# A change to a kernel

A Trainium2 kernel in raw Bass. Each change is traced through the code before it is run; then its result is given, and at the end why.

## The inputs

From the reference program:

~~~python
D_MODEL = 1024
BATCH = 1
SEQ = 2048
DEPTH = 1
CHUNK = 64
Q_BLOCK = 128
MIX_WIDTH = D_MODEL
DIFF_WIDTH = MIX_WIDTH // 2
HGRN_WIDTH = MIX_WIDTH - DIFF_WIDTH
DIFF_HEAD_DIM = 64
DIFF_HEADS = DIFF_WIDTH // (2 * DIFF_HEAD_DIM)
HGRN_EXPAND = 128
HGRN_HEADS = HGRN_WIDTH // HGRN_EXPAND
HGRN_DK = HGRN_EXPAND
HGRN_DV = HGRN_WIDTH // HGRN_HEADS
D_FF = ((8 * D_MODEL + 3 * 256 - 1) // (3 * 256)) * 256
NORM_EPS = 1e-6
IN_WIDTHS = (
    2 * DIFF_HEADS * DIFF_HEAD_DIM,
    2 * DIFF_HEADS * DIFF_HEAD_DIM,
    DIFF_HEADS * 2 * DIFF_HEAD_DIM,
    HGRN_HEADS * HGRN_DK,
    HGRN_HEADS * HGRN_DK,
    HGRN_HEADS * HGRN_DV,
    HGRN_HEADS * HGRN_DV,
)
D_IN = sum(IN_WIDTHS)
SPLIT_POINTS = tuple(int(v) for v in np.cumsum(IN_WIDTHS)[:-1])
kernel_name = "hymba_diffattn_hgrn2_trunk"
_drawn_inputs = setup_inputs
def setup_inputs(seed: int = 0) -> dict:
    key = jax.random.key(seed)
    ks = jax.random.split(key, 17)
    def normal(k, shape, scale):
        return jax.random.normal(k, shape, jnp.float32) * scale
    return {
        "x": normal(ks[0], (BATCH, SEQ, D_MODEL), 1.0),
        "attn_norm_g": 1.0 + normal(ks[1], (DEPTH, D_MODEL), 0.02),
        "w_in": normal(ks[2], (DEPTH, D_MODEL, D_IN), D_MODEL ** -0.5),
        "q_norm_g": 1.0 + normal(ks[3], (DEPTH, DIFF_HEAD_DIM), 0.02),
        "k_norm_g": 1.0 + normal(ks[4], (DEPTH, DIFF_HEAD_DIM), 0.02),
        "lambda_q1": normal(ks[5], (DEPTH, DIFF_HEAD_DIM), 0.1),
        "lambda_k1": normal(ks[6], (DEPTH, DIFF_HEAD_DIM), 0.1),
        "lambda_q2": normal(ks[7], (DEPTH, DIFF_HEAD_DIM), 0.1),
        "lambda_k2": normal(ks[8], (DEPTH, DIFF_HEAD_DIM), 0.1),
        "subln_g": 1.0 + normal(ks[9], (DEPTH, 2 * DIFF_HEAD_DIM), 0.02),
        "lower_bounds": normal(ks[10], (DEPTH, HGRN_HEADS * HGRN_DK), 0.1),
        "hgrn_norm_g": 1.0 + normal(ks[11], (DEPTH, HGRN_DV), 0.02),
        "w_out": normal(ks[12], (DEPTH, MIX_WIDTH, D_MODEL), MIX_WIDTH ** -0.5),
        "ffn_norm_g": 1.0 + normal(ks[13], (DEPTH, D_MODEL), 0.02),
        "w_gate": normal(ks[14], (DEPTH, D_MODEL, D_FF), D_MODEL ** -0.5),
        "w_up": normal(ks[15], (DEPTH, D_MODEL, D_FF), D_MODEL ** -0.5),
        "w_down": normal(ks[16], (DEPTH, D_FF, D_MODEL), D_FF ** -0.5),
    }
def setup_inputs(seed=0):
    import zlib
    import numpy as np
    out = dict(_drawn_inputs(seed))
    spreads = {}
    factors = {'q_norm_g': 4.432,
     'k_norm_g': 5.52,
     'lambda_q1': 8.0,
     'lambda_k2': 2.952,
     'subln_g': 4.934,
     'hgrn_norm_g': 6.869,
     'ffn_norm_g': 4.325}
    for name, (base, spread) in spreads.items():
        noise = np.random.default_rng([zlib.crc32(name.encode()), seed]).standard_normal(out[name].shape)
        drawn = base * np.exp(spread * noise) if base else spread * noise
        out[name] = __import__('jax').numpy.asarray(drawn.astype(out[name].dtype))
    for name, factor in factors.items():
        out[name] = (out[name] * factor).astype(out[name].dtype)
    return out
~~~

## The kernel

This version passes the check below. Parts that the changes do not touch are left out, as marked.

~~~python
import math
from contextlib import ExitStack
import concourse.bass as bass
from concourse import mybir
P = 128
D = 1024
SEQ = 2048
DH = 64
HEADS = 4
W = 512
D_FF = 2816
EPS = 1e-6
LINE = 512
LAM_INIT = 0.8 - 0.6
TB = 512
BLOCKS = SEQ // TB
SUB = TB // P
HGRN_LEVELS = P.bit_length() - 1
KS = D // P
UC = 256
UT = UC // P
HALF_SLABS = KS // 2
FS = D_FF // P
OPERANDS = 7
AT_B11, AT_T2, AT_T4, AT_T3, AT_T1, AT_B21, AT_B22 = range(OPERANDS)
AT_A11, AT_S2, AT_A22, AT_S3, AT_S1, AT_A12, AT_S4, AT_A21 = range(OPERANDS + 1)
FF_A11, FF_A12, FF_S2, FF_S3, FF_A22, FF_S1, FF_S4 = range(OPERANDS)
# ... lines 28 to 32 left out
class Count:
    def __init__(self, sem, credit=0):
        self.sem, self.credit = sem, credit
    def wait(self, eng, value):
        eng.wait_ge(self.sem, value + self.credit)
class Alloc:
    used = 0
    def __init__(self, nc, ctx, prefix):
        self.nc, self.ctx, self.prefix = nc, ctx, prefix
    def place(self, name, shape, dt):
        size = -(-math.prod(shape[1:]) * (1 if dt == mybir.dt.uint8 else 4) // 32) * 32
        Alloc.used += size
        self.ctx.callback(Alloc.free, size)
        return self.ctx.enter_context(self.nc.sbuf_tensor(f"{self.prefix}_{name}", shape, dt))
    @staticmethod
    def free(size):
        Alloc.used -= size
    def sb(self, name, shape, dt=F32):
        gap = -Alloc.used % LINE
        if gap and math.prod(shape[1:]) * 4 >= LINE:
            self.place(f"{name}_gap", [P, gap // 4], F32)
        return self.place(name, shape, dt)
    def bank(self, name):
        return self.ctx.enter_context(self.nc.psum_tensor(f"{self.prefix}_{name}", [P, 512], F32))
    def sem(self, name):
        return self.ctx.enter_context(self.nc.semaphore(f"{self.prefix}_{name}"))
def make_constants(nc, ident, pair_sel, ones, eps):
    with ExitStack() as ctx:
# ... lines 61 to 71 left out
        def _(dve):
# ... lines 73 to 76 left out
            for m in range(2):
                part = slice(m * DH, (m + 1) * DH)
                nc.vector.memset(pair_sel[part, m:m + 1], 1.0)
def make_level_masks(nc, pool, masks, work, made):
# ... lines 81 to 83 left out
    for m in range(masks.shape[1]):
# ... lines 85 to 88 left out
        view = work[:].rearrange("p (a n j) -> p a n j", a=chunks, j=j)
# ... lines 90 to 97 left out
def load_quadrants(sp, source, pair, dst, sem):
    view = source.rearrange("(s p) n -> p s n", p=P)
    for at, k, f in ((AT_A21, 0, 1), (AT_A22, 1, 1), (AT_A11, 0, 0), (AT_A12, 1, 0)):
        col = (2 * pair + f) * P
        sp.dma_start(dst[:, at], view[:, k * HALF_SLABS:(k + 1) * HALF_SLABS, col:col + P]).then_inc(sem, 16)
def sum_quadrants(nc, pool, f, made, done):
    nc.gpsimd.tensor_tensor(f[:, AT_S1], f[:, AT_A21], f[:, AT_A22], ALU.add).then_inc(made, 1)
    nc.gpsimd.tensor_tensor(f[:, AT_S3], f[:, AT_A11], f[:, AT_A21], ALU.subtract).then_inc(made, 1)
    pool.wait_ge(made, done + 1)
# ... lines 107 to 112 stand in the diff
    def __init__(self, a, landed, shared, lent):
        self.k_in, self.q_in, self.rf_in, self.rqk_in, self.small_in = landed
        self.shared, self.lent = shared, lent
        queries = lent[:, 1, :].rearrange("p (w m n) -> p w m n", w=2, m=2)
        self.q_hl, self.q_lh = queries[:, 0], queries[:, 1]
        self.v = lent[:, 0, :].bitcast(F32).rearrange("p (t n) -> p t n", n=P)
        self.k = a.sb("k", [P, 2, TB], F32R)
        self.rf = a.sb("rf", [P, HEADS, TB])
        self.lams = a.sb("lams", [P, 4, DH])
# ... lines 122 to 127 stand in the diff
    for tile, names in ((q_hl, ("qk_hi", "qk_lo")), (q_lh, ("qk_lo", "qk_hi"))):
        for part, name in zip((slice(0, DH), slice(DH, P)), names):
            sp.dma_start(tile[part].bitcast(F32), head_rows(mid[name], h, 0, tokens)).then_inc(sem, 16)
def load_keys(sp, mid, h, tokens, dst, sem):
    for part, name in ((slice(0, DH), "qk_hi"), (slice(DH, P), "qk_lo")):
        sp.dma_start(dst[part].bitcast(F32), head_rows(mid[name], h, W, tokens)).then_inc(sem, 16)
def load_features(sp, scratch, b, dst, sem):
    sp.dma_start(dst, scratch[:, b * TB:(b + 1) * TB].rearrange("(h p) n -> p h n", p=P)).then_inc(sem, 16)
def project(nc, x, attn_g, w_in, q_g, k_g, ident, pair_sel, eps, out, masks, early, lambdas, subln_g, hgrn_g, w_out,
            out_operands):
    KH = KS // 2
    Q, K, V, HQ, HF, HI, HG = range(7)
    ORDER = (Q, K, HF, HQ, HG, HI, V)
    UNITS = 2 * len(ORDER)
    TOTAL = BLOCKS * UNITS
    GROUPS = BLOCKS * len(ORDER)
    SQUARE_UNIT, SCALE_UNIT = 4, 6
    FIRST_PIECE = 8
    SLABS = {8: (0, 1, 2), 10: (3, 4, 5), 12: (6, 7)}
# ... lines 147 to 151 left out
    with ExitStack() as ctx:
# ... lines 153 to 164 left out
        w_raw = [a.sb(f"w_raw{b}", [P, KH, W]) for b in range(2)]
        w_hi = [a.sb(f"w_hi{b}", [P, KH, W], F32R) for b in range(2)]
        w_lo = [a.sb(f"w_lo{b}", [P, KH, W], F32R) for b in range(2)]
# ... lines 168 to 174 left out
        prod = [a.bank(f"prod{t}") for t in range(SUB)]
# ... lines 176 to 188 left out
        w_hi_made = a.sem("w_hi_made")
        w_lo_made = a.sem("w_lo_made")
# ... lines 191 to 213 left out
        stored = [a.sem(f"stored{b}") for b in range(2)]
# ... lines 215 to 234 left out
        def _(sp):
            def load_x(nb, t):
                sp.dma_start(x_tok[:, t, :], x[nb * TB + t * P:nb * TB + (t + 1) * P, :]).then_inc(x_in[t], 16)
            def load_w(n):
                g, half = divmod(n % UNITS, 2)
                src = w_view[:, half * KH:(half + 1) * KH, ORDER[g] * W:(ORDER[g] + 1) * W]
                sp.dma_start(w_raw[n % 2][:], src).then_inc(w_in_sem[n % 2], 16)
# ... lines 242 to 334 left out
            def split_w(n):
                act.wait_ge(w_in_sem[n % 2], 16 * (n // 2 + 1))
                if n >= 2 and n % 2 == 0:
                    act.wait_ge(half_done, n // 2)
                elif n >= 2:
                    act.wait_ge(tile_done, n // 2 * SUB)
                nc.scalar.activation(w_hi[n % 2][:], w_raw[n % 2][:], ACT.Copy).then_inc(w_hi_made, 1)
# ... lines 342 to 427 left out
            def split_w(n):
                dve.wait_ge(w_hi_made, n + 1)
                nc.vector.tensor_tensor(w_lo[n % 2][:], w_raw[n % 2][:], w_hi[n % 2][:].bitcast(F32), ALU.subtract).then_inc(w_lo_made, 1)
# ... lines 431 to 577 left out
def mix_tokens(nc, mid, ident, eps, mask, mix, early, out_operands, first_full, first_full_in, first_b, first_b_in):
    C = P
    LEVELS = HGRN_LEVELS
    CH = TB // C
    HALF = HEADS // 2
    HC = HALF * CH
    RUN = C // 2
# ... lines 585 to 595 left out
    GROUP = 512 // P
# ... lines 597 to 599 left out
    STAGES = 3
    CHUNKS = SEQ // 512 + HEADS
    TURNS = SEQ // 512
    FIRST_CHUNK_STEP = 3
# ... lines 604 to 610 left out
    runs, at = {}, 0
# ... lines 612 to 658 left out
        first = 2 * (j - FIRST_CHUNK_STEP)
# ... lines 660 to 671 left out
    with ExitStack() as ctx:
# ... lines 673 to 699 left out
        ring = ctx.enter_context(nc.psum_tensor("att_ring", [P, RING * 512], F32))
# ... lines 701 to 705 left out
        whole = [None] + [r.sb(f"whole{m}", [P, HEADS * TB >> m]) for m in range(1, LEVELS + 1)]
# ... lines 707 to 742 left out
        stored = [a.sem(f"stored{b}") for b in range(STAGES)]
# ... lines 744 to 1120 left out
        def _(pe):
# ... lines 1122 to 1161 left out
            def turn_chunk(h, c):
# ... lines 1163 to 1170 left out
                for t in range(GROUP):
                    src = o_all[h % 2][:, c * GROUP + t, :] if c < TURNS else ro[:, t, (c - TURNS) * C:(c - TURNS + 1) * C]
                    last = pe.transpose(turned[slot % 2][:, t * P:(t + 1) * P], src, ident[:])
                last.then_inc(slot_turned, 1)
            def fill(h, n):
# ... lines 1176 to 1187 left out
                elif kind == "level":
# ... lines 1189 to 1191 left out
                    for hc in range(HC):
# ... lines 1193 to 1195 left out
                        dst = out[:, hc * RUN:(hc + 1) * RUN].rearrange("p (n j) -> p n j", j=1 << at)
# ... lines 1197 to 1218 left out
            for s in range(TOTAL + 2):
# ... lines 1220 to 1248 left out
                        weigh(s - 1, g)
                    if g + 2 in groups:
                        turn(s - 1, g + 2)
# ... lines 1252 to 1258 stand in the diff
    GROUPS = OUT_GROUPS + 2 * PER_HALF
    STARTS = (0, OUT_GROUPS, OUT_GROUPS + PER_HALF)
    ENDS = (*STARTS[1:], GROUPS)
    PER_TURN = OUT_GROUPS // 2
    X, Y, Z, V = range(4)
    BANK_OF = (X, Y, Z, Y, V, X, V)
    TILE21, TILE11, TILE22, TILE12 = range(4)
# ... lines 1266 to 1279 stand in the diff
        rms = a.sb("rms", [P, 2 * OUT_GROUPS])
        rrms = a.sb("rrms", [P, 2 * OUT_GROUPS])
        x_tok = silu[:].rearrange("p (f t) n -> p f (t n)", f=2)
        h_tok = ff_sum[:].rearrange("p (f t) n -> p f (t n)", f=2)
        quads = results[1][:].rearrange("p (k f) (s n) -> p k f s n", k=2, n=P)
# ... lines 1285 to 1287 left out
        full_in = [first_full_in, a.sem("full_in")]
        b_in = [*first_b_in, *(a.sem(f"b_in{i}") for i in range(len(first_b), OPERANDS))]
# ... lines 1290 to 1293 left out
        a_lo_made = a.sem("a_lo_made")
        b_hi_made = a.sem("b_hi_made")
        b_lo_made = a.sem("b_lo_made")
        prod_done = a.sem("prod_done")
# ... lines 1298 to 1309 left out
        h_scaled = a.sem("h_scaled")
        slab_turned = a.sem("slab_turned")
        slab_read = a.sem("slab_read")
# ... lines 1313 to 1321 stand in the diff
        def opens_set(g):
            return g in STARTS
        def closes_set(g):
# ... lines 1325 to 1327 left out
        def ups_before(g):
            return max(0, g - OUT_GROUPS) // 2
# ... lines 1330 to 1333 left out
        def c21(g):
            return results[place_of(g)][:, 0, :]
        def c12(g):
            return results[place_of(g)][:, 1, :]
        def c22(g):
            return results[place_of(g)][:, 2, :]
        def ff11():
            return results[1][:, 3, :]
# ... lines 1342 to 1350 left out
        def _(sp):
# ... lines 1352 to 1377 left out
            def operand_of(p, at):
                half, t = divmod(p, PER_TURN)
                return operands[half, at][:, t * HALF_SLABS * P:(t + 1) * HALF_SLABS * P]
            def store_quads(p):
                sp.wait_ge(slab_read, 2 * HALF_SLABS * (p + 1))
                for at, k, f in ((AT_B22, 1, 1), (AT_B21, 1, 0), (AT_B11, 0, 0)):
                    sp.dma_start(operand_of(p, at), results[1][:, 2 * k + f, :]).then_inc(quads_stored, 16)
            def store_t(p, first, end):
                for n in range(first, end):
                    at, src = ((AT_T3, t3[:]), (AT_T1, results[1][:, 1, :]), (AT_T2, results[1][:, 3, :]), (AT_T4, results[1][:, 2, :]))[n]
                    sp.wait_ge(t_made, 4 * p + n + 1)
                    sp.dma_start(operand_of(p, at), src).then_inc(t_stored, 16)
            def ff_place(g, at):
                half, q = divmod(g - OUT_GROUPS, PER_HALF)
                return ff[at][:, half * PER_TURN:(half + 1) * PER_TURN, q // 2, :]
            def store(g, tile):
                src = ff11() if tile == TILE11 else result(g, tile)
                at = {TILE11: FF_A11, TILE21: FF_A12, TILE22: FF_A22}[tile]
                sp.wait_ge(used, 4 * g + tile + 1)
# ... lines 1397 to 1404 stand in the diff
            load_x(0)
            sp.dma_start(g_col[:], ffn_g.rearrange("(s p) -> p s", p=P), allow_slow_non_contiguous=True).then_inc(gains_in, 16)
            for g in range(GROUPS):
                p = turns(g)
                for pos in range(OPERANDS):
# ... lines 1410 to 1422 left out
                    if pos == 1 and p is not None:
                        if g < OUT_GROUPS:
                            load_x(g)
                        if not closes_set(g):
                            load_a(g + 2)
                    if pos == (4 if g < OUT_GROUPS else 5) and p is not None:
# ... lines 1429 to 1434 stand in the diff
                    store(g, TILE11)
# ... lines 1436 to 1445 stand in the diff
                pool.wait_ge(full_in[g % 2], 64 * (g // 2 + 1))
                sum_quadrants(nc, pool, full[g % 2], sums_made, 4 * (g - 1))
            def differences(p):
                b11, b12, b21, b22 = (results[1][:, n, :] for n in range(4))
                pool.wait_ge(slab_read, 2 * HALF_SLABS * (p + 1))
                if p:
                    pool.wait_ge(t_stored, 16 * 4 * p)
                nc.gpsimd.tensor_tensor(t3[:], b22, b12, ALU.subtract).then_inc(t_made, 1)
                pool.wait_ge(t_made, 4 * p + 1)
                nc.gpsimd.tensor_tensor(b12, b12, b11, ALU.subtract).then_inc(t_made, 1)
                pool.wait_ge(t_made, 4 * p + 2)
                pool.wait_ge(quads_stored, 16 * 3 * (p + 1))
                nc.gpsimd.tensor_tensor(b22, b22, b12, ALU.subtract).then_inc(t_made, 1)
                pool.wait_ge(t_made, 4 * p + 3)
# ... lines 1460 to 1476 stand in the diff
                if g + 1 < GROUPS:
                    sums(g + 1)
                if turns(g) is not None:
# ... lines 1480 to 1486 stand in the diff
                first, end, sums, after = ((0, 2, 3, 2), (2, 4, 3, 4), (4, 7, 4, 7))[batch]
                if g:
                    act.wait_ge(sums_made, 4 * (g - 1) + sums)
                    act.wait_ge(prod_done, OPERANDS * (g - 1) + after)
                nc.scalar.activation(a_hi[:, first:end], full[g % 2][:, first:end], ACT.Copy).then_inc(a_hi_made, 1)
            def high_b(n, i):
                act.wait_ge(b_in[i], 16 * (n + 1))
                nc.scalar.activation(b_hi[i][:], b_lo[i].bitcast(F32), ACT.Copy).then_inc(b_hi_made, 1)
            def sigmoid(g, tile):
                if tile == TILE11:
                    act.wait_ge(prod_done, OPERANDS * g + 6)
# ... lines 1498 to 1529 left out
            def read_slab(p, s):
# ... lines 1531 to 1534 left out
                src = turned[s % 2][:].rearrange("p (k f n) -> p k f n", k=2, n=P)
# ... lines 1536 to 1543 left out
            for g in range(GROUPS):
                p = turns(g)
                for pos in range(OPERANDS):
# ... lines 1547 to 1574 left out
                    if g >= OUT_GROUPS and not is_up(g):
# ... lines 1576 to 1578 left out
                        if pos == 6:
                            sigmoid(g, TILE22)
                    if pos == 6 and 0 < g < OUT_GROUPS:
                        root(g, 1, TILE22)
                    if closes_set(g) and pos >= OPERANDS - EARLY:
                        high_b(set_of(g) + 1, pos - (OPERANDS - EARLY))
# ... lines 1585 to 1590 stand in the diff
                first, end = ((0, 2), (2, 4), (4, 7))[batch]
                dve.wait_ge(a_hi_made, 3 * g + batch + 1)
                nc.vector.tensor_tensor(a_lo[:, first:end], full[g % 2][:, first:end], a_hi[:, first:end].bitcast(F32),
                                        ALU.subtract).then_inc(a_lo_made, 1)
            def low_b(n, i):
                dve.wait_ge(b_hi_made, OPERANDS * n + i + 1)
                nc.vector.tensor_tensor(b_lo[i], b_lo[i].bitcast(F32), b_hi[i][:].bitcast(F32), ALU.subtract).then_inc(b_lo_made, 1)
            def use(g, tile):
                if tile == TILE11:
                    dve.wait_ge(prod_done, OPERANDS * g + 6)
                else:
                    dve.wait_ge({TILE12: c12_made, TILE21: c21_made, TILE22: c22_made}[tile], g + 1)
                if g < OUT_GROUPS:
                    f, t = PLACE[tile]
                    dst = x_tok[:, f, t * TB:(t + 1) * TB]
# ... lines 1606 to 1610 left out
                else:
# ... lines 1612 to 1615 left out
                    dst = ff11() if tile == TILE11 else result(g, tile)
# ... lines 1617 to 1636 left out
            def make_c22(g):
                dve.wait_ge(prod_done, OPERANDS * g + 5)
                dve.wait_ge(c21_made, g + 1)
                nc.vector.tensor_tensor(c22(g), v_bank[:], c22(g), ALU.add).then_inc(c22_made, 1)
            def make_c12(g):
                dve.wait_ge(prod_done, OPERANDS * g + 7)
                dve.wait_ge(u2_made, g + 1)
                nc.vector.tensor_tensor(c12(g), v_bank[:], c12(g), ALU.add).then_inc(c12_made, 1)
            def invert(p, f):
                n, done = 2 * p + f, 2 * p + 2 - f
                dve.wait_ge(rms_made, done)
                nc.vector.reciprocal(rrms[:, n:n + 1], rms[:, n:n + 1]).then_inc(rrms_made, 1)
# ... lines 1649 to 1654 stand in the diff
            low(0, 1)
            low_b(0, 2)
            for g in range(GROUPS):
                p = turns(g)
                for pos in range(OPERANDS):
# ... lines 1660 to 1680 left out
                        if pos == 1:
                            low(g, 2)
                    if pos == 2 and not opens_set(g) and g + 1 < GROUPS:
# ... lines 1684 to 1689 stand in the diff
                        use(g, TILE21)
                    if pos == 6 and g:
                        use(g, TILE11)
                        use(g, TILE22)
                    if closes_set(g) and pos >= OPERANDS - EARLY:
# ... lines 1695 to 1701 left out
        def _(pe):
# ... lines 1703 to 1717 left out
            for g in range(GROUPS):
                n, p = set_of(g), turns(g)
                banks = (x_bank[g % 2], y_bank, z_bank, v_bank)
                for pos in range(OPERANDS):
                    dst = banks[BANK_OF[pos]][:].rearrange("p (t n) -> p t n", n=P)
                    opens = pos in (0, 1, 2, 4)
# ... lines 1724 to 1741 left out
                    for s in range(HALF_SLABS):
                        hi, lo = right(b_hi[pos][:], n, s), right(b_lo[pos], n, s)
                        pe.matmul(dst, a_hi[:, pos, s, :], hi, start=opens and s == 0, stop=False, skip_group_check=True)
                        pe.matmul(dst, a_hi[:, pos, s, :], lo, start=False, stop=False, skip_group_check=True)
                        last = pe.matmul(dst, a_lo[:, pos, s, :], hi, start=False, stop=s == HALF_SLABS - 1, skip_group_check=True)
                    last.then_inc(prod_done, 1)
                    if p is not None and pos in turned_after(g):
# ... lines 1749 to 1755 stand in the diff
    B11, B21, T2, T3, T4, T1, B22 = range(OPERANDS)
    STEPS = OPERANDS * PAIRS
# ... lines 1758 to 1788 stand in the diff
        evicted = a.sem("evicted")
        block = ctx.enter_context(nc.Block())
        w_view = w_down.rearrange("(s j p) n -> p s j n", j=2, p=P)
        left, right = slice(0, COLS), slice(COLS, D)
        LIES = {B11: (0, left), B21: (1, left), T2: (1, right), T3: (1, right), T4: (1, right), T1: (0, right), B22: (1, right)}
        SUMS = {B11: 0, B21: 0, T2: 2, T3: 1, T4: 3, T1: 1, B22: 0}
# ... lines 1795 to 1800 left out
        def out_place(n):
            o, q = divmod(n, PAIRS)
            row, col = ENDS[o]
            first = (2 * q + row) * P
# ... lines 1805 to 1813 left out
        def _(sp):
            def load_w(i):
                o, k = divmod(i, SLABS)
                if i >= RAWS:
                    sp.wait_ge(w_lo_made, i - RAWS + 1)
                j, cols = {B11: (0, left), B21: (1, left), T2: (slice(0, 2), slice(0, D)), T3: (slice(0, 2), right),
                           T4: (slice(0, 2), slice(0, D)), T1: (0, slice(0, D)), B22: (1, right)}[o]
                sp.dma_start(w_raw[i % RAWS][:, j, cols], w_view[:, k, j, cols]).then_inc(w_in[i % RAWS], 16)
            def load_f(n):
                o, q = divmod(n, PAIRS)
                for c, part in enumerate(PARTS):
                    if n >= 2:
                        sp.wait_ge(f_lo_made, len(PARTS) * (n - 2) + c + 1)
                    sp.dma_start(f_raw[n % 2][:, part, :], ff[o][:, q, part, :]).then_inc(f_in[n % 2 * len(PARTS) + c], 16)
            def load_x(n):
                rows, cols = out_place(n)
                e = out_index(n)
                if e >= OUTS:
                    sp.wait_ge(stored[e % OUTS], 16 * (e // OUTS))
                sp.dma_start(x_tile[e % OUTS][:], x_mid[rows, cols]).then_inc(x_in[e % OUTS], 16)
            def store(n):
                rows, cols = out_place(n)
# ... lines 1836 to 1850 stand in the diff
                    load_x(n + 1)
                for i in pieces_at(n + 2):
                    load_w(i)
# ... lines 1854 to 1857 left out
            for b in range(OUTS):
                sp.wait_ge(stored[b], 16 * len(range(b, len(ENDS) * PAIRS, OUTS)))
        @block.gpsimd
        def _(pool):
            def sums(i):
# ... lines 1863 to 1865 left out
                done = sums_through(i) - SUMS[o]
                if SUMS[o]:
                    pool.wait_ge(w_in[i % RAWS], 16 * (i // RAWS + 1))
                if o == T3:
                    nc.gpsimd.tensor_tensor(b22, b22, b12, ALU.subtract).then_inc(w_summed, 1)
                if o in (T1, T2, T4):
                    nc.gpsimd.tensor_tensor(b12, b12, b11, ALU.subtract).then_inc(w_summed, 1)
                if o == T4:
                    nc.gpsimd.tensor_tensor(b22, b22, b21, ALU.subtract).then_inc(w_summed, 1)
# ... lines 1875 to 1880 stand in the diff
        def _(act):
            def split_w(i):
                o, k = divmod(i, SLABS)
                if SUMS[o]:
                    act.wait_ge(w_summed, sums_through(i))
                else:
                    act.wait_ge(w_in[i % RAWS], 16 * (i // RAWS + 1))
# ... lines 1888 to 1894 stand in the diff
                    if n >= 2:
                        act.wait_ge(tile_done, n - 1)
# ... lines 1897 to 1905 stand in the diff
                if n + 1 < STEPS:
                    split_f(n + 1)
                if 1 <= n <= PAIRS:
                    copy_first(n - 1)
                for i in pieces_at(n):
                    split_w(i)
        @block.vector
        def _(dve):
            def split_w(i):
# ... lines 1915 to 1921 stand in the diff
                    dve.wait_ge(f_hi_made, len(PARTS) * n + c + 1)
                    nc.vector.tensor_tensor(f_lo[n % 2][:, part, :], f_raw[n % 2][:, part, :],
                                            f_hi[n % 2][:, part, :].bitcast(F32), ALU.subtract).then_inc(f_lo_made, 1)
            def add_kept(n):
                o, q = divmod(n, PAIRS)
                e = out_index(n)
# ... lines 1928 to 1934 stand in the diff
                    return
# ... lines 1936 to 1942 stand in the diff
                        dve.wait_ge(x_added, x_adds_before(n) + 1)
# ... lines 1944 to 1955 stand in the diff
                o, q = divmod(n, PAIRS)
                if n:
                    evict(n - 1)
# ... lines 1959 to 1966 left out
        def _(pe):
            for n in range(STEPS):
                o, q = divmod(n, PAIRS)
                hi, lo, wh, wl, dst = f_hi[n % 2], f_lo[n % 2], w_hi[o % 2], w_lo[o % 2], prod[q][:]
                if o == B21:
                    pe.wait_ge(first_copied, q + 1)
                elif o:
                    pe.wait_ge(evicted, n - 2 * PAIRS + 1)
                opens, closes = o in OPENS, o in ENDS or o == T3
                for s in range(SLABS):
                    for c, part in enumerate(PARTS):
                        if s == part.start:
# ... lines 1979 to 1987 stand in the diff
    def scratch(name, shape):
        return nc.dram_tensor(name, shape, F32).ap()
    mid = {
        "qk_hi": scratch("qk_hi", (2 * W, SEQ)), "qk_lo": scratch("qk_lo", (2 * W, SEQ)),
# ... lines 1992 to 1996 left out
    x_mid = scratch("x_mid", (SEQ, D))
    out_operands = scratch("out_operands", (OPERANDS, P, HALF_SLABS * TB))
    operands = scratch("operands", (2, OPERANDS, P, HALF_SLABS * TB))
    ff = scratch("ff", (OPERANDS, P, SEQ // P // 2, FS // 2, P))
    with ExitStack() as ctx:
        a = Alloc(nc, ctx, "all")
        ident, ones = (a.sb(n, [P, P]) for n in ("ident", "ones"))
        pair_sel = a.sb("pair_sel", [P, 2])
        eps = a.sb("eps", [P, 1])
# ... lines 2006 to 2011 stand in the diff
            shared = lending.sb("shared", [P, 2, HEADS * TB])
            lent = lending.sb("lent", [P, 3, HALF_SLABS * TB], F32R)
            first_full = shared[:].rearrange("p a (b s n) -> p (a b) s n", s=HALF_SLABS, n=P)
            first_b = [lent[:, i, :] for i in range(3)]
            with ExitStack() as both:
                early = First(Alloc(nc, both, "early"), early_in, shared, lent)
                masks = Alloc(nc, both, "level").sb("masks", [P, HGRN_LEVELS, HEADS // 2 * TB // 2], mybir.dt.uint8)
# ... lines 2019 to 2029 stand in the diff
def kernel(**inputs):
    import numpy as _np
# ... lines 2032 to 2047 left out
~~~

## The check

Each version is built for the chip and then run in the instruction-level simulator with its race detector on. The run must end, and the outputs must be finite and agree with the reference within bounds. A version can fail by a data race, a semaphore race, a deadlock, NaN or inf, wrong values, a read of memory that it has not written, or a refusal by the build. The simulator fills memory that was never written with NaN and refuses most reads of bytes that still belong to an earlier tile.

## Change 1, to the kernel above

~~~diff
--- before.py
+++ after.py
@@ -107,6 +107,20 @@
     nc.gpsimd.tensor_tensor(f[:, AT_S2], f[:, AT_S1], f[:, AT_A11], ALU.subtract).then_inc(made, 1)
     pool.wait_ge(made, done + 3)
     nc.gpsimd.tensor_tensor(f[:, AT_S4], f[:, AT_A12], f[:, AT_S2], ALU.subtract).then_inc(made, 1)
+def store_ff_sums(sp, ff, q, ahead):
+    half, q = divmod(q, FS)
+    for at, src in zip((FF_S1, FF_S3, FF_S2, FF_S4), (ahead.ff_sum[:, 0, :], ahead.results[:, 1, :], ahead.ff_sum[:, 1, :], ahead.ff_sum[:, 2, :])):
+        dst = ff[at][:, half * (SEQ // P // 4):(half + 1) * (SEQ // P // 4), q // 2, :]
+        sp.dma_start(dst, src.rearrange("p (t n) -> p t n", n=P)).then_inc(ahead.ff_sums_stored, 16)
+def sum_ff(nc, pool, ahead, done):
+    a12, a21, a22, a11 = (ahead.results[:, n, :] for n in range(4))
+    s1, s2, s4 = (ahead.ff_sum[:, n, :] for n in range(3))
+    nc.gpsimd.tensor_tensor(s1, a21, a22, ALU.add).then_inc(ahead.ff_summed, 1)
+    pool.wait_ge(ahead.ff_summed, done + 1)
+    nc.gpsimd.tensor_tensor(a21, a11, a21, ALU.subtract).then_inc(ahead.ff_summed, 1)
+    nc.gpsimd.tensor_tensor(s2, s1, a11, ALU.subtract).then_inc(ahead.ff_summed, 1)
+    pool.wait_ge(ahead.ff_summed, done + 3)
+    nc.gpsimd.tensor_tensor(s4, a12, s2, ALU.subtract).then_inc(ahead.ff_summed, 1)
 def load_operand(sp, source, dst, sem):
     sp.dma_start(dst[:].bitcast(F32), source).then_inc(sem, 16)
 class First:
@@ -122,6 +136,32 @@
         self.g_col, self.rg_col = a.sb("g_col", [P, 1]), a.sb("rg_col", [P, 1])
     def rows(self, t):
         return self.shared[:, t, :].rearrange("p (h n) -> p h n", n=TB)
+class Ahead:
+    PIECES = 4
+    def __init__(self, a, sems, shared, lent):
+        self.w_in, self.f_in = sems[:self.PIECES], sems[self.PIECES:self.PIECES + 2]
+        self.w_hi_made, self.w_lo_made, self.f_hi_made, self.f_lo_made, self.ff_summed, self.ff_sums_stored = sems[self.PIECES + 2:-3]
+        self.stored = sems[-3:]
+        self.full = a.sb("full", [P, OPERANDS + 1, HALF_SLABS, P])
+        self.results = a.sb("results", [P, 4, TB])
+        self.ff_sum = a.sb("ff_sum", [P, 4, TB])
+        last_full = self.full[:].rearrange("p (a b) s n -> p a (b s n)", a=2)
+        self.w_raw = [t.rearrange("p (j n) -> p j n", j=2) for t in (shared[:, 0, :], shared[:, 1, :], last_full[:, 0], last_full[:, 1])]
+        slabs = FS // 2
+        operand = [lent[:, i, 0:slabs * P].rearrange("p (s n) -> p s n", n=P) for i in range(3)]
+        self.f_raw, self.f_hi, self.f_lo = operand[0].bitcast(F32), operand[1], operand[2]
+        self.w_hi, self.w_lo = (lent[:, i, slabs * P:slabs * P + 512] for i in (1, 2))
+        self.parts = (slice(0, slabs // 2 + 1), slice(slabs // 2 + 1, slabs))
+    @staticmethod
+    def sems_needed():
+        return Ahead.PIECES + 2 + 6 + 3
+    def load_pieces(self, sp, w_down, pieces):
+        view = w_down.rearrange("(s j p) n -> p s j n", j=2, p=P)
+        for k in pieces:
+            sp.dma_start(self.w_raw[k][:, 0, 0:512], view[:, k, 0, 0:512]).then_inc(self.w_in[k], 16)
+    def load_left(self, sp, ff):
+        for c, part in enumerate(self.parts):
+            sp.dma_start(self.f_raw[:, part, :], ff[FF_A11][:, 0, part, :]).then_inc(self.f_in[c], 16)
 def head_rows(scratch, h, base, tokens):
     return scratch[h * P + base:h * P + base + P, tokens].rearrange("(m p) n -> p m n", p=DH)
 def load_queries(sp, mid, h, tokens, q_hl, q_lh, sem):
@@ -1252,7 +1292,7 @@
                 for head, c in chunks_at(s):
                     turn_chunk(head, c)
 def feed(nc, x, mix, ffn_g, w_gate, w_up, ident, eps, x_mid, out_operands, operands, ff, first_full, first_full_in,
-         first_b, first_b_in):
+         first_b, first_b_in, ahead, w_down):
     PAIRS = FS // 2
     OUT_GROUPS = SEQ // P // 2
     PER_HALF = 2 * PAIRS
@@ -1266,14 +1306,14 @@
     PLACE = {TILE21: (1, 0), TILE11: (0, 0), TILE22: (1, 1), TILE12: (0, 1)}
     with ExitStack() as ctx:
         a = Alloc(nc, ctx, "feed")
-        full = [first_full, a.sb("full", [P, OPERANDS + 1, HALF_SLABS, P])[:]]
+        full = [first_full, ahead.full[:]]
         a_hi = a.sb("a_hi", [P, OPERANDS, HALF_SLABS, P], F32R)
         a_lo = a.sb("a_lo", [P, OPERANDS, HALF_SLABS, P], F32R)
         b_hi = [a.sb(f"b_hi{i}", [P, HALF_SLABS * TB], F32R) for i in range(OPERANDS)]
         b_lo = [*first_b, *(a.sb(f"b_lo{i}", [P, HALF_SLABS * TB], F32R)[:] for i in range(len(first_b), OPERANDS))]
-        results = [a.sb(f"results{k}", [P, 4, TB]) for k in range(2)]
+        results = [a.sb("results0", [P, 4, TB]), ahead.results]
         silu = a.sb("silu", [P, 4, TB])
-        ff_sum = a.sb("ff_sum", [P, 4, TB])
+        ff_sum = ahead.ff_sum
         t3 = a.sb("t3", [P, HALF_SLABS * P])
         g_col = a.sb("g_col", [P, KS])
         sumsq = a.sb("sumsq", [P, 2 * OUT_GROUPS])
@@ -1313,9 +1353,7 @@
         t_made = a.sem("t_made")
         quads_stored = a.sem("quads_stored")
         t_stored = a.sem("t_stored")
-        ff_summed = a.sem("ff_summed")
-        stored = [a.sem(f"stored{i}") for i in range(3)]
-        ff_sums_stored = a.sem("ff_sums_stored")
+        ff_summed, stored, ff_sums_stored = ahead.ff_summed, ahead.stored, ahead.ff_sums_stored
         block = ctx.enter_context(nc.Block())
         def set_of(g):
             return sum(1 for s in STARTS[1:] if g >= s)
@@ -1397,8 +1435,7 @@
                 sp.dma_start(ff_place(g, at), src.rearrange("p (t n) -> p t n", n=P)).then_inc(stored[tile], 16)
             def store_sums(g):
                 sp.wait_ge(ff_summed, 4 * (ups_before(g) + 1))
-                for at, src in zip((FF_S1, FF_S3, FF_S2, FF_S4), (ff_sum[:, 0, :], c12(g), ff_sum[:, 1, :], ff_sum[:, 2, :])):
-                    sp.dma_start(ff_place(g, at), src.rearrange("p (t n) -> p t n", n=P)).then_inc(ff_sums_stored, 16)
+                store_ff_sums(sp, ff, g - OUT_GROUPS, ahead)
             for i in range(len(first_b), OPERANDS):
                 load_b(0, i)
             load_a(1)
@@ -1429,6 +1466,15 @@
                         store_quads(p)
                     if pos == (5 if g < OUT_GROUPS else 6) and p is not None:
                         store_t(p, 0, 2)
+                    if g == GROUPS - 1 and pos == 2:
+                        sp.wait_ge(a_lo_made, 3 * (GROUPS - 1))
+                        ahead.load_pieces(sp, w_down, (0, 1))
+                        sp.wait_ge(prod_done, OPERANDS * g + 1)
+                        for tile in range(3):
+                            sp.wait_ge(stored[tile], 16 * PAIRS)
+                        ahead.load_left(sp, ff)
+                        sp.wait_ge(a_lo_made, 3 * GROUPS)
+                        ahead.load_pieces(sp, w_down, (2, 3))
                     if pos == 5 and is_up(g):
                         store(g, TILE21)
                 if is_up(g):
@@ -1436,10 +1482,6 @@
                     store(g, TILE22)
                 if closes_set(g):
                     load_a(g + 2)
-            store_sums(GROUPS - 1)
-            for tile in (TILE11, TILE21, TILE22):
-                sp.wait_ge(stored[tile], 16 * ups_before(GROUPS))
-            sp.wait_ge(ff_sums_stored, 4 * 16 * ups_before(GROUPS))
         @block.gpsimd
         def _(pool):
             def sums(g):
@@ -1460,17 +1502,10 @@
                 nc.gpsimd.tensor_tensor(b21, b22, b21, ALU.subtract).then_inc(t_made, 1)
             def ff_sums(g):
                 done = 4 * ups_before(g)
-                a11, a12, a21, a22 = ff11(), c21(g), c12(g), c22(g)
-                s1, s2, s4 = (ff_sum[:, n, :] for n in range(3))
                 pool.wait_ge(used, 4 * (g + 1))
                 if done:
                     pool.wait_ge(ff_sums_stored, 16 * done)
-                nc.gpsimd.tensor_tensor(s1, a21, a22, ALU.add).then_inc(ff_summed, 1)
-                pool.wait_ge(ff_summed, done + 1)
-                nc.gpsimd.tensor_tensor(a21, a11, a21, ALU.subtract).then_inc(ff_summed, 1)
-                nc.gpsimd.tensor_tensor(s2, s1, a11, ALU.subtract).then_inc(ff_summed, 1)
-                pool.wait_ge(ff_summed, done + 3)
-                nc.gpsimd.tensor_tensor(s4, a12, s2, ALU.subtract).then_inc(ff_summed, 1)
+                sum_ff(nc, pool, ahead, done)
             for g in range(GROUPS):
                 if opens_set(g):
                     pool.wait_ge(b_lo_made, OPERANDS * (set_of(g) + 1) - 1)
@@ -1480,7 +1515,6 @@
                     differences(turns(g))
                 if g > OUT_GROUPS and is_up(g - 1):
                     ff_sums(g - 1)
-            ff_sums(GROUPS - 1)
         @block.scalar
         def _(act):
             def high(g, batch):
@@ -1585,6 +1619,12 @@
                 if opens_set(g):
                     high(g + 1, 0)
                     high(g + 1, 1)
+            act.wait_ge(prod_done, OPERANDS * (GROUPS - 1) + 2)
+            for c, part in enumerate(ahead.parts):
+                act.wait_ge(ahead.f_in[c], 16)
+                nc.scalar.activation(ahead.f_hi[:, part, :], ahead.f_raw[:, part, :], ACT.Copy).then_inc(ahead.f_hi_made, 1)
+            act.wait_ge(ahead.w_in[0], 16)
+            nc.scalar.activation(ahead.w_hi, ahead.w_raw[0][:, 0, 0:512], ACT.Copy).then_inc(ahead.w_hi_made, 1)
         @block.vector
         def _(dve):
             def low(g, batch):
@@ -1649,6 +1689,14 @@
             def use_first():
                 for tile in (TILE21, TILE11, TILE22):
                     use(0, tile)
+            def low_ahead():
+                dve.wait_ge(prod_done, OPERANDS * (GROUPS - 1) + 3)
+                for c, part in enumerate(ahead.parts):
+                    dve.wait_ge(ahead.f_hi_made, c + 1)
+                    nc.vector.tensor_tensor(ahead.f_lo[:, part, :], ahead.f_raw[:, part, :], ahead.f_hi[:, part, :].bitcast(F32),
+                                            ALU.subtract).then_inc(ahead.f_lo_made, 1)
+                dve.wait_ge(ahead.w_hi_made, 1)
+                nc.vector.tensor_tensor(ahead.w_lo, ahead.w_raw[0][:, 0, 0:512], ahead.w_hi.bitcast(F32), ALU.subtract).then_inc(ahead.w_lo_made, 1)
             low(0, 0)
             low_b(0, 0)
             low_b(0, 1)
@@ -1684,6 +1732,8 @@
                         low(g + 1, 0)
                     if pos == 4 and not opens_set(g) and g + 1 < GROUPS:
                         low(g + 1, 1)
+                    if g == GROUPS - 1 and pos == 5:
+                        low_ahead()
                     if pos == 5:
                         make_c22(g)
                     if pos == 5 and g:
@@ -1749,7 +1799,7 @@
                         s = 2 * turned_after(g).index(pos)
                         turn_slab(p, s)
                         turn_slab(p, s + 1)
-def down(nc, ff, w_down, x_mid, y, stored):
+def down(nc, ff, w_down, x_mid, y, stored, ahead):
     PAIRS = SEQ // P // 2
     SLABS = FS // 2
     COLS = 512
@@ -1758,31 +1808,30 @@
     PIECES = OPERANDS * SLABS
     RAWS = 5
     OUTS = len(stored)
-    PARTS = (slice(0, SLABS // 2 + 1), slice(SLABS // 2 + 1, SLABS))
+    PARTS = ahead.parts
+    UPS = FS
     ENDS = {B21: (0, 0), T4: (1, 0), T1: (1, 1), B22: (0, 1)}
     OPENS = (B11, T2, T4, T1)
     AHEAD = [(0, 1), (2,), (3,), (4, 5), (6,), (7,), (8, 9), (10,)]
     assert len(AHEAD) == PAIRS
     with ExitStack() as ctx:
         a = Alloc(nc, ctx, "down")
-        w_raw = [a.sb(f"w_raw{b}", [P, 2, D]) for b in range(RAWS)]
-        w_hi = [a.sb(f"w_hi{b}", [P, SLABS, COLS], F32R) for b in range(2)]
-        w_lo = [a.sb(f"w_lo{b}", [P, SLABS, COLS], F32R) for b in range(2)]
-        f_raw = [a.sb(f"f_raw{b}", [P, SLABS, P]) for b in range(2)]
-        f_hi = [a.sb(f"f_hi{b}", [P, SLABS, P], F32R) for b in range(2)]
-        f_lo = [a.sb(f"f_lo{b}", [P, SLABS, P], F32R) for b in range(2)]
-        v2 = [a.sb(f"v2{q}", [P, COLS]) for q in range(PAIRS)]
-        u2 = [a.sb(f"u2{q}", [P, COLS]) for q in range(PAIRS)]
+        w_raw = [*ahead.w_raw, *(a.sb(f"w_raw{b}", [P, 2, D])[:] for b in range(ahead.PIECES, RAWS))]
+        w_hi, w_lo = ([[first, *(t[:, k, :] for k in range(SLABS - 1))], [u[:, k, :] for k in range(SLABS)]]
+                      for first, t, u in ((ahead.w_hi, a.sb("w_hi0", [P, SLABS - 1, COLS], F32R), a.sb("w_hi1", [P, SLABS, COLS], F32R)),
+                                          (ahead.w_lo, a.sb("w_lo0", [P, SLABS - 1, COLS], F32R), a.sb("w_lo1", [P, SLABS, COLS], F32R))))
+        f_raw = [ahead.f_raw, a.sb("f_raw1", [P, SLABS, P])[:]]
+        f_hi = [ahead.f_hi, a.sb("f_hi1", [P, SLABS, P], F32R)[:]]
+        f_lo = [ahead.f_lo, a.sb("f_lo1", [P, SLABS, P], F32R)[:]]
+        v2 = [a.sb(f"v2{q}", [P, COLS])[:] for q in range(PAIRS)]
+        u2 = [t[:, n, :] for t in (ahead.results, ahead.ff_sum) for n in range(4)]
         x_tile = [a.sb(f"x_tile{b}", [P, COLS]) for b in range(OUTS)]
         prod = [a.bank(f"prod{q}") for q in range(PAIRS)]
-        w_in = [a.sem(f"w_in{b}") for b in range(RAWS)]
-        f_in = [a.sem(f"f_in{b}") for b in range(2 * len(PARTS))]
+        w_in = [*ahead.w_in, *(a.sem(f"w_in{b}") for b in range(ahead.PIECES, RAWS))]
+        f_in = [*ahead.f_in, *(a.sem(f"f_in{b}") for b in range(len(PARTS), 2 * len(PARTS)))]
         x_in = [a.sem(f"x_in{b}") for b in range(OUTS)]
         w_summed = a.sem("w_summed")
-        w_hi_made = a.sem("w_hi_made")
-        w_lo_made = a.sem("w_lo_made")
-        f_hi_made = a.sem("f_hi_made")
-        f_lo_made = a.sem("f_lo_made")
+        w_hi_made, w_lo_made, f_hi_made, f_lo_made = ahead.w_hi_made, ahead.w_lo_made, ahead.f_hi_made, ahead.f_lo_made
         tile_done = a.sem("tile_done")
         first_copied = a.sem("first_copied")
         x_added = a.sem("x_added")
@@ -1836,15 +1885,21 @@
                 e = out_index(n)
                 sp.wait_ge(evicted, n - PAIRS + 1)
                 sp.dma_start(y[rows, cols], x_tile[e % OUTS][:]).then_inc(stored[e % OUTS], 16)
-            load_w(0)
-            load_f(0)
-            for i in range(1, SLABS):
+            def store_last_sums():
+                sp.wait_ge(ahead.ff_summed, 4 * UPS)
+                store_ff_sums(sp, ff, 2 * FS - 1, ahead)
+            for i in range(ahead.PIECES, SLABS):
                 load_w(i)
             load_f(1)
+            store_last_sums()
             for n in range(2):
                 for i in pieces_at(n):
                     load_w(i)
             for n in range(STEPS):
+                if n + 2 == PAIRS // 2:
+                    for tile in range(3):
+                        sp.wait_ge(ahead.stored[tile], 16 * UPS)
+                    sp.wait_ge(ahead.ff_sums_stored, 4 * 16 * UPS)
                 if n + 2 < STEPS:
                     load_f(n + 2)
                 if ends(n + 1):
@@ -1875,6 +1930,7 @@
                 if o in (T2, T4):
                     pool.wait_ge(w_summed, done + SUMS[o] - 1)
                     nc.gpsimd.tensor_tensor(b22, b22, b12, ALU.subtract).then_inc(w_summed, 1)
+            sum_ff(nc, pool, ahead, 4 * (UPS - 1))
             for i in range(PIECES):
                 sums(i)
         @block.scalar
@@ -1888,7 +1944,7 @@
                 if o >= 2:
                     act.wait_ge(tile_done, (o - 1) * PAIRS)
                 j, cols = LIES[o]
-                nc.scalar.activation(w_hi[o % 2][:, k, :], w_raw[i % RAWS][:, j, cols], ACT.Copy).then_inc(w_hi_made, 1)
+                nc.scalar.activation(w_hi[o % 2][k], w_raw[i % RAWS][:, j, cols], ACT.Copy).then_inc(w_hi_made, 1)
             def split_f(n):
                 for c, part in enumerate(PARTS):
                     act.wait_ge(f_in[n % 2 * len(PARTS) + c], 16 * (n // 2 + 1))
@@ -1897,9 +1953,7 @@
                     nc.scalar.activation(f_hi[n % 2][:, part, :], f_raw[n % 2][:, part, :], ACT.Copy).then_inc(f_hi_made, 1)
             def copy_first(q):
                 act.wait_ge(tile_done, q + 1)
-                nc.scalar.activation(v2[q][:], prod[q][:], ACT.Copy).then_inc(first_copied, 1)
-            split_w(0)
-            split_f(0)
+                nc.scalar.activation(v2[q], prod[q][:], ACT.Copy).then_inc(first_copied, 1)
             for i in range(1, SLABS):
                 split_w(i)
             for n in range(STEPS):
@@ -1915,7 +1969,7 @@
                 o, k = divmod(i, SLABS)
                 j, cols = LIES[o]
                 dve.wait_ge(w_hi_made, i + 1)
-                nc.vector.tensor_tensor(w_lo[o % 2][:, k, :], w_raw[i % RAWS][:, j, cols], w_hi[o % 2][:, k, :].bitcast(F32),
+                nc.vector.tensor_tensor(w_lo[o % 2][k], w_raw[i % RAWS][:, j, cols], w_hi[o % 2][k].bitcast(F32),
                                         ALU.subtract).then_inc(w_lo_made, 1)
             def split_f(n):
                 for c, part in enumerate(PARTS):
@@ -1928,7 +1982,7 @@
                 kept = {T4: v2, T1: v2, B22: u2}[o][q]
                 dve.wait_ge(x_in[e % OUTS], 16 * (e // OUTS + 1))
                 dve.wait_ge(evicted, {T4: T3, T1: T3, B22: T2}[o] * PAIRS - PAIRS + q + 1)
-                nc.vector.tensor_tensor(x_tile[e % OUTS][:], x_tile[e % OUTS][:], kept[:], ALU.add).then_inc(x_added, 1)
+                nc.vector.tensor_tensor(x_tile[e % OUTS][:], x_tile[e % OUTS][:], kept, ALU.add).then_inc(x_added, 1)
             def evict(n):
                 o, q = divmod(n, PAIRS)
                 if o == B11:
@@ -1936,7 +1990,7 @@
                 dve.wait_ge(tile_done, n + 1)
                 if o in ENDS:
                     e = out_index(n)
-                    dst = other = x_tile[e % OUTS]
+                    dst = other = x_tile[e % OUTS][:]
                     if o == B21:
                         dve.wait_ge(x_in[e % OUTS], 16 * (e // OUTS + 1))
                     else:
@@ -1944,12 +1998,14 @@
                 else:
                     dst, other = {T2: u2, T3: v2}[o][q], v2[q]
                     dve.wait_ge(first_copied, q + 1)
+                    if o == T2 and q == 0:
+                        for tile in range(3):
+                            dve.wait_ge(ahead.stored[tile], 16 * UPS)
+                        dve.wait_ge(ahead.ff_sums_stored, 4 * 16 * UPS)
                 if o == T4:
-                    nc.vector.tensor_tensor(dst[:], other[:], prod[q][:], ALU.subtract).then_inc(evicted, 1)
+                    nc.vector.tensor_tensor(dst, other, prod[q][:], ALU.subtract).then_inc(evicted, 1)
                 else:
-                    nc.vector.tensor_tensor(dst[:], prod[q][:], other[:], ALU.add).then_inc(evicted, 1)
-            split_w(0)
-            split_f(0)
+                    nc.vector.tensor_tensor(dst, prod[q][:], other, ALU.add).then_inc(evicted, 1)
             for i in range(1, SLABS):
                 split_w(i)
             for n in range(STEPS):
@@ -1979,9 +2035,9 @@
                             pe.wait_ge(f_lo_made, len(PARTS) * n + c + 1)
                     if q == 0:
                         pe.wait_ge(w_lo_made, o * SLABS + s + 1)
-                    pe.matmul(dst, hi[:, s, :], wh[:, s, :], start=opens and s == 0, stop=False, skip_group_check=True)
-                    pe.matmul(dst, hi[:, s, :], wl[:, s, :], start=False, stop=False, skip_group_check=True)
-                    last = pe.matmul(dst, lo[:, s, :], wh[:, s, :], start=False, stop=closes and s == SLABS - 1, skip_group_check=True)
+                    pe.matmul(dst, hi[:, s, :], wh[s], start=opens and s == 0, stop=False, skip_group_check=True)
+                    pe.matmul(dst, hi[:, s, :], wl[s], start=False, stop=False, skip_group_check=True)
+                    last = pe.matmul(dst, lo[:, s, :], wh[s], start=False, stop=closes and s == SLABS - 1, skip_group_check=True)
                 last.then_inc(tile_done, 1)
 def hybrid_trunk_kernel(nc, x, attn_norm_g, w_in, q_norm_g, k_norm_g, lambda_q1, lambda_k1, lambda_q2, lambda_k2,
                         subln_g, lower_bounds, hgrn_norm_g, w_out, ffn_norm_g, w_gate, w_up, w_down, out):
@@ -2006,6 +2062,7 @@
         y_stored = [a.sem(f"y_stored{b}") for b in range(4)]
         early_in = [a.sem(f"early_{n}_in") for n in ("k", "q", "rf", "rqk", "small")]
         first_full_in, *first_b_in = (a.sem(f"first_{n}_in") for n in ("full", "b0", "b1", "b2"))
+        ahead_sems = [a.sem(f"ahead{n}") for n in range(Ahead.sems_needed())]
         make_constants(nc, ident, pair_sel, ones, eps)
         with ExitStack() as whole:
             lending = Alloc(nc, whole, "lend")
@@ -2019,11 +2076,12 @@
                 last_spent = project(nc, x[0], attn_norm_g[0], w_in[0], q_norm_g[0], k_norm_g[0], ident, pair_sel, eps, mid, masks,
                                      early, (lambda_q1[0], lambda_k1[0], lambda_q2[0], lambda_k2[0]), subln_g[0], hgrn_norm_g[0],
                                      w_out[0], out_operands)
-                nc.gpsimd.sem_clear(range(first_b_in[-1].num + 1, last_spent + 1))
+                nc.gpsimd.sem_clear(range(ahead_sems[-1].num + 1, last_spent + 1))
                 mix_tokens(nc, mid, ident, eps, masks, mix, early, out_operands, first_full, first_full_in, first_b, first_b_in)
+            ahead = Ahead(Alloc(nc, whole, "ahead"), ahead_sems, shared, lent)
             feed(nc, x[0], mix, ffn_norm_g[0], w_gate[0], w_up[0], ident, eps, x_mid, out_operands, operands, ff, first_full,
-                 first_full_in, first_b, first_b_in)
-        down(nc, ff, w_down[0], x_mid, out[0], y_stored)
+                 first_full_in, first_b, first_b_in, ahead, w_down[0])
+            down(nc, ff, w_down[0], x_mid, out[0], y_stored, ahead)
 _INS = ['x', 'attn_norm_g', 'w_in', 'q_norm_g', 'k_norm_g', 'lambda_q1', 'lambda_k1', 'lambda_q2', 'lambda_k2',
         'subln_g', 'lower_bounds', 'hgrn_norm_g', 'w_out', 'ffn_norm_g', 'w_gate', 'w_up', 'w_down']
 _OUTS = [((1, 2048, 1024), 'float32')]
~~~

### Trace

1. The diff, hunk by hunk.
   - `store_ff_sums` and `sum_ff`: the last feed stage's sum code as free functions over `ahead.results` and `ahead.ff_sum`.
   - `Ahead`: 15 semaphores; `full`, `results`, `ff_sum`; views of `shared` and `lent` for down's first operands.
   - `feed`: `full[1]`, `results[1]`, `ff_sum`, `ff_summed`, `stored`, `ff_sums_stored` come from `ahead`. SP loads four weight pieces and one operand in the last group. The final sums, their stores and the closing waits are removed.
   - ScalarE tail and `low_ahead` make `f_hi`, `w_hi`, `f_lo`, `w_lo`.
   - `down`: takes these buffers, starts at piece 4 and step 1, performs the last sums and stores, and waits later. `u2` lies in `results` and `ff_sum`.
   - Top level: `ahead_sems`, the shifted `sem_clear`, `ahead` allocated under `whole`, and `down` moved inside it.

2. Constants. `FS` = 22, feed's `PAIRS` = 11, `OUT_GROUPS` = 8, `PER_HALF` = 22, `GROUPS` = 52, last g = 51. `ups_before(52)` = 22 = `UPS`. In `store_ff_sums`, `divmod(q, FS)` equals the old `divmod(g - OUT_GROUPS, PER_HALF)`, and `SEQ // P // 4` = 4 = `PER_TURN`. The last call has q = 43 = 51 - 8. These agree.

3. Operands of the sums. Before: a11 = `ff11()` (index 3), a12 = `c21` (0), a21 = `c12` (1), a22 = `c22` (2). After: `a12, a21, a22, a11` = 0, 1, 2, 3. The S3 source is `results[:, 1, :]`, the old `c12(g)`. All are SBUF, so legal for GpSimd.

4. Semaphore slices. `sems_needed` = 4+2+6+3 = 15. `sems[6:-3]` has six entries for six names and `sems[-3:]` gives `stored`. The `sem_clear` now begins after `ahead_sems[-1]`, and no ahead semaphore is raised before `feed`.

5. Space in feed. Moved, not added: lend 16+24, ahead 16+8+8, feed 14+14+56+32+8+8+2 KiB, which is 206 KiB as before. Down: 40+32 = 72 KiB under `whole`, `w_raw4` 8, hi/lo weights 20+22+20+22 = 84, three operands of 5.5 = 16.5, `v2` 16, `x_tile` 4 × 2 = 8. That makes 204.5 KiB, or 209,408 bytes. Constants and alignment of about 1,536 bytes bring 210,944, under the limit (the Trainium skill's SBUF page: about 208 KiB usable). It fits.

6. Pieces 0 and 1 land on `shared`, which is `full[0]`, last used by g = 50. SP waits `a_lo_made >= 153`, all lows through g = 50. Each low waits for its high, and each high of g = 50 waits `sums_made`, so ScalarE, VectorE and GpSimd have finished there. Pieces 2 and 3 land on `ahead.full` after `a_lo_made >= 156`. `low(51, 0)`, `low(51, 1)` belong to g = 50, and `low(51, 2)` comes at pos 0, before `low_ahead` at pos 5. No cycle there.

7. `load_left` writes `lent[:, 0, 0:1408]`, part of `b_lo[0]`. Last reader is the matmul of pos 0 in g = 51; `prod_done >= 358` covers it. `f_hi` and `w_hi` lie in `lent[:, 1, ...]` up to column 1920 of 2048; ScalarE waits 359. `f_lo` and `w_lo` lie in `lent[:, 2, ...]`; VectorE waits 360. Each covers the matching operand.

8. Does `load_left` read bytes of `ff` that have landed? It reads row 0, all 11 slabs, written by the 11 ups of half 0. The wait is `stored[tile] >= 176`. By then 21 stores per tile are issued: could later partial increments fill the count? TILE11 always lies in `results[1][:, 3, :]`, so its next write must follow the previous store. At most the newest store is in flight, and 176 of 336 is far below it. Up groups have place 1 (sources named in `store_ff_sums`), so the other two tiles are in the same case. Closed.

9. Can the last group deadlock? VectorE at pos 5 waits `f_hi_made`, which ScalarE raises only after its whole loop. PE pos 6 accumulates on `v_bank`, so it must follow `make_c22`, which is behind `low_ahead`. A ScalarE step of g = 51 waiting for `prod_done` 364 or `c22_made` would close a cycle. The printed ones: `sigmoid` runs only for `not is_up(g)`, `root` only below `OUT_GROUPS`, and highs only for later groups. Lines 1547 to 1574 are left out, so this rests partly on them. No printed line closes the cycle. SP's waits before the loads need only pos 0 and VectorE work up to pos 0.

10. Removed wait: `ff_sums(51)` waited `ff_sums_stored >= 16 * 84` before overwriting `s1`. In `down`, `sum_ff` has no such wait. Could the DMA of group 49's sums still read `ff_sum[:, 0, :]`? S3 of group 49 is stored from `results[1][:, 1, :]`, and `c12(51)` is written there inside feed. That write needs the S3 store landed, and since four DMAs share the semaphore only the full 84 × 16 proves it. The waiting line is left out, but the original needs it for the same bytes; the block boundary then orders GpSimd behind that engine. The `used` wait closes likewise: VectorE's uses finish before feed's block ends.

11. Stores of g = 51 may be in flight when `down` starts. They read indices 0, 2, 3 of `results`; `sum_ff` writes only index 1 and `ff_sum`. `ahead` survives feed's exit, so no buffer is freed beneath them.

12. `u2` covers exactly those bytes: eight slots of 512. First write is `evict` at T2, q = 0, behind `stored >= 352` on all three tiles and `ff_sums_stored >= 1408`. The last sums' stores follow `ff_summed >= 88`, so GpSimd's reads are finished too.

13. Down's counts. Pieces 0..3 are on `w_in[0..3]`; piece 4 uses the fresh fifth. `load_w(5)` waits `w_lo_made >= 1`, made in feed, then the count becomes 32, matching `16 * (5 // 5 + 1)`. ScalarE does pieces 1..10 with `w_hi_made` already 1; VectorE waits i + 1. Step 0 needs `f_lo_made` 1 and 2, made. `load_f(2)` waits 1 and 2 and raises `f_in[0]` to 32, as `split_f(2)` expects.

14. Reads of `ff` in down. Steps 1, 2, 3 read rows 1..3, half 0, already proven on SP. Before `load_f(4)`, n = 2, SP waits for all stores. Every later operand, the sums included, follows. `store_last_sums` is issued before that wait and depends only on GpSimd's first work, so it ends. `sum_ff` with done = 84 waits 85 and 87, correct for its four increments.

15. Forms. `w_hi[o % 2][k]` is a list of APs, 1 + 10 and 11 entries; matmul uses `wh[s]`. `kept`, `other`, `dst` are APs with `[:]` removed consistently. Slab 0's reuse at o = 2 waits `tile_done >= 8`, which also covers `lent`.

16. Weighing. Every printed count, lifetime and byte range agrees. The riskiest new access is the unguarded `s1` write in `sum_ff`, closed by the wait that `c12(51)` needs for the S3 store; next is VectorE waiting on ScalarE's tail at pos 5, where no printed line forms a cycle. The forecast is a pass.

Verdict before the run: it passes the check (chance of passing: 77 in 100).

### Result

The version passed the check.

## Why change 1 passed

A near version failed with a data race:

~~~text
RaceCondition: Single-core race (core 0)
WRITE(lend_shared) without proper synchronization with prior op READ(lend_shared) which is DVE instruction #1633, but this WRITE is only synchronized with DVE instructions through #1632. The current op is SDMA packets on HWDGE queue of SP (qSPDynamicHW) engines 0,1,2,3,4,5,6,7,8,9,10,11,12,13,14,15 (#751 on engine 0).
Prior Instruction I-16806 : DVE TensorTensor wait:S[feed_a_hi_made]>=153 out=[dt.float32r@feed_a_lo_set+2048:[[3584, 128], [1, 1536]]] in=[dt.float32@lend_shared_set+2048:[[4096, 128], [1, 1536]], dt.float32@feed_a_hi_set+2048:[[3584, 128], [1, 1536]]] op=AluOpType.subtract  update:S[feed_a_lo_made]++1
[cut]
~~~

From that version to this one:

~~~diff
--- before.py
+++ after.py
@@ -1468,4 +1468,5 @@
                         store_t(p, 0, 2)
                     if g == GROUPS - 1 and pos == 2:
+                        sp.wait_ge(a_lo_made, 3 * (GROUPS - 1))
                         ahead.load_pieces(sp, w_down, (0, 1))
                         sp.wait_ge(prod_done, OPERANDS * g + 1)
~~~

The riskiest reuse is in the last group, g = 51. `load_pieces(sp, w_down, (0, 1))` has SP write the first 512 columns of `shared[:, 0, :]` and of `shared[:, 1, :]`, which are bytes of `full[0]`. Their last readers are the splits for g = 50. The line `sp.wait_ge(a_lo_made, 3 * (GROUPS - 1))` waits for 153, which `low(50, 2)` raises, since 3 * 50 + 3 = 153. Each `low` waits for its `high`, and each `high` of g = 50 for `sums_made`, so ScalarE and GpSimd have finished there too.

The near version lacks only this line. Its message names the pair. The prior read is a DVE TensorTensor with wait `feed_a_hi_made` >= 153, which is batch 2 of g = 50. It reads `lend_shared` from element 2048 for 1536 elements: operands 4 to 6, three times 4 * 128. The write is an SDMA packet on SP's queue, ordered with DVE only through #1632, one instruction short of #1633.

The deciding rule comes from the message and the code: a DMA write must be ordered behind the last engine read of its bytes, here by a semaphore. Pieces 2 and 3 have the matching wait for 156, and `load_left` has `prod_done` >= 358.

On a chip. No chip run of this version is shown, and a pass in the simulator leaves that open.

The trace in hindsight. The forecast was right. Step 6 decided it: it names the `a_lo_made >= 153` wait, the last `low` of g = 50 and the bytes of `full[0]`, the same pair as in the near version's message. Step 16 ranked another access, the `s1` write in `sum_ff`, as riskiest.

The recounted values hold: 153, 156, 358 to 360, 209,408 bytes, 84 sum stores, 352 and 1408.

Steps 9 and 10 rested on left-out lines: ScalarE's last-group waits, and the wait before `c12` is rewritten. The pass settles, for the simulator, that no cycle arises at pos 5 and that no race is reported on `s1`.

To carry over. When a prefetch for the next stage is moved into the last group and lands on a lent buffer, find the last instruction that reads those bytes. Check that the DMA queue is ordered behind that very instruction, not only behind the one before it.
